# A change to a kernel

A Trainium2 kernel in raw Bass. Each change is traced through the code before it is run; then its result is given, and at the end why.

## The inputs

From the reference program:

~~~python
D_MODEL = 1024
BATCH = 1
SEQ = 256
DEPTH = 2
N_MIXERS = 2
N_MAMBA = (DEPTH + 1) // 2
N_MOBA = DEPTH // 2
SSM_EXPAND = 2
SSM_D_INNER = SSM_EXPAND * D_MODEL
SSM_HEAD_DIM = 64
SSM_HEADS = SSM_D_INNER // SSM_HEAD_DIM
SSM_GROUPS = 8
SSM_HEADS_PER_GROUP = SSM_HEADS // SSM_GROUPS
SSM_STATE = 128
SSM_CONV = 4
SSM_CHUNK = 256
SSM_CONV_DIM = SSM_D_INNER + 2 * SSM_GROUPS * SSM_STATE
SSM_IN_DIM = SSM_D_INNER + SSM_CONV_DIM + SSM_HEADS
ATTN_HEAD_DIM = 64
ATTN_HEADS = D_MODEL // ATTN_HEAD_DIM
MOBA_BLOCK = 256
MOBA_TOPK = 3
MOBA_Q_CHUNK = 16
ALIBI_MAX_BIAS = 8.0
D_FF = 2816
RMS_EPS = 1e-6
N_A_LAYERS = (DEPTH + 1) // 2
N_B_LAYERS = DEPTH // 2
Q_BLOCK = 128
SB_HEADS = 16
SB_HEAD_DIM = D_MODEL // SB_HEADS
DSA_HEADS = 16
DSA_LATENT = 128
DSA_V_DIM = D_MODEL // DSA_HEADS
IDX_HEADS = 8
IDX_DIM = 64
TOPK_MAX = 256
DSA_IN = DSA_HEADS * DSA_LATENT + DSA_LATENT + IDX_HEADS * IDX_DIM + IDX_DIM + IDX_HEADS
NUM_BUCKETS = 32
MAX_DISTANCE = 128
CONV_W = 3
def setup_inputs(seed=0):
    out = dict(first_inputs(seed))
    for name, value in second_inputs(seed + 1).items():
        if name != "x":
            out[name + "_2"] = value
    return out
def setup_inputs(seed=0):
    import zlib
    import numpy as np
    out = dict(_drawn_inputs(seed))
    spreads = {}
    factors = {'ssm_conv_b': 6.287,
     'ssm_d': 5.198,
     'ssm_norm_w': 3.286,
     'ada_b_2': 3.425,
     'norm_mix_2': 3.035,
     'norm_ffn_2': 2.69,
     'dsa_q_norm_2': 8.0,
     'dsa_k_norm_2': 8.0,
     'ffn_conv_b_2': 8.0}
    for name, (base, spread) in spreads.items():
        noise = np.random.default_rng([zlib.crc32(name.encode()), seed]).standard_normal(out[name].shape)
        drawn = base * np.exp(spread * noise) if base else spread * noise
        out[name] = __import__('jax').numpy.asarray(drawn.astype(out[name].dtype))
    for name, factor in factors.items():
        out[name] = (out[name] * factor).astype(out[name].dtype)
    return out
~~~

## The kernel

This version passes the check below. Parts that the changes do not touch are left out, as marked.

~~~python
from contextlib import ExitStack
import numpy as np
import concourse.bass as bass
from concourse import mybir
F32 = mybir.dt.float32
F32R = mybir.dt.float32r
BF16 = mybir.dt.bfloat16
ALU = mybir.AluOpType
ACT = mybir.ActivationFunctionType
AX = mybir.AxisListType
P = 128
T = 256
D = 1024
KT = D // P
# ... lines 15 to 22 stand in the diff
NEG = -1e30
GONE = -3e38
EXP_LN = "natural_log_exp_and_others"
SILU = "silu_and_others"
STAGES = ["ffn", "mamba", "ffn", "ffn", "moba", "ffn", "sb", "cffn", "dsa", "cffn"]
NJOB = len(STAGES)
RESCALED = 6
GROUP_HEADS = 4
GROUPS = {"ffn": NFB, "cffn": NFB, "mamba": 8, "moba": 4, "sb": 4, "dsa": 4}
NBLK = {"ffn": 3 * NFB, "cffn": 3 * NFB, "mamba": 32, "moba": 16, "sb": 16, "dsa": 15}
RING = {"ffn": 3, "cffn": 3, "mamba": 4, "moba": 4, "sb": 4, "dsa": 3}
# ... lines 34 to 36 left out
CONST_COLS = [("ones", P), ("tri", P), ("triL", P), ("ident", P),
              ("dist", 384), ("causal", 384), ("strict", P), ("slope8", 16), ("mod4", 4), ("gmask", 8), ("fold", P),
              ("onehot", 384)]
def offsets(cols):
    at, out = 0, {}
    for name, n in cols:
        out[name] = (at, n)
        at += n
    return out, at
PARAMS, NPARAM = offsets(PARAM_COLS)
CONSTS, NCONST = offsets(CONST_COLS)
def constants():
# ... lines 49 to 52 left out
    def put(name, v):
        at, n = CONSTS[name]
        out[:v.shape[0], at:at + n] = v
# ... lines 56 to 64 left out
    put("fold", p % 32 == c % 32)
# ... lines 66 to 70 left out
    nf = np.maximum(n, 1).astype(np.float32)
    large = 16 + (np.log(nf / np.float32(16)) / np.float32(np.log(8.0)) * np.float32(16)).astype(np.int32)
# ... lines 73 to 78 stand in the diff
        self.first = []
        self.slot, self.use = [], []
        used = [0] * NSLOT
        for kind in stages:
            self.first.append(len(self.slot))
# ... lines 84 to 91 left out
        for st, kind in enumerate(stages):
            for name, n in self.steps(st, kind).items():
                self.base.setdefault(name, {})[st] = total.get(name, 0)
                total[name] = total.get(name, 0) + n
# ... lines 96 to 102 left out
    def steps(self, st, kind):
# ... lines 104 to 108 left out
        if kind in ("ffn", "cffn"):
# ... lines 110 to 117 left out
        if kind in ("moba", "sb", "dsa"):
            out |= {"sc": 4 * g, "qev": g, "lg": 4 * g, "ptp": 4 * g, "ptc": 4 * g, "pv": 2 * g,
                    "ahi": 2 * g, "alo": 2 * g}
        if kind in ("moba", "sb"):
            out |= {"kev": g, "vev": g}
        if kind in ("moba", "dsa"):
# ... lines 124 to 131 left out
class Steps:
    def __init__(self, eng, plan, sems):
        self.eng, self.plan, self.sems = eng, plan, sems
        self.trips = 1
    def loop(self, a, b):
        self.trips = b - a
        with self.eng.Fori(a, b) as i:
            yield i
        self.trips = 1
    def inc(self, name, ins):
        ins.then_inc(self.sems[name], 1)
        self.plan.tally[name] = self.plan.tally.get(name, 0) + self.trips
        return ins
    def wait(self, name, st, i=0, a=0, b=0):
        v = self.plan.base[name][st] + b + 1
        v = i * a + v if a else v
        if isinstance(v, int) and v <= 0:
            return
        self.eng.wait_ge(self.sems[name], v)
    def block(self, st, i=0, a=0, b=0, it=None):
        plan, at = self.plan, self.plan.first[st] + b
        if it is None:
            g = at + i * a
            if g >= plan.nblk:
                return None
            return g, plan.slot[g], plan.use[g]
        g0 = at + it[0] * a
        for n in range(*it):
            g = at + n * a
            assert plan.slot[g] == plan.slot[g0] and plan.use[g] == plan.use[g0] + n - it[0]
        return i * a + at, plan.slot[g0], i + (plan.use[g0] - it[0])
def build(nc, weights, mods, params, consts, xin, out, stages=None):
    stages = stages or STAGES
    plan = Plan(stages)
    NST = len(stages)
    with ExitStack() as ctx:
        def sb(name, shape, dt=F32):
            return ctx.enter_context(nc.sbuf_tensor(name, shape, dt))
# ... lines 170 to 172 left out
        x = sb("x", [P, KT, T])
        h_hi = sb("h_hi", [P, KT, T], F32R)
# ... lines 175 to 184 stand in the diff
        con = sb("con", [P, NCONST])
        conb = sb("conb", [P, 4 * P + 384], BF16)
        ws_hi = sb("ws_hi", [P, 8 * 40], F32R)
# ... lines 188 to 194 stand in the diff
        a_hi = sb("a_hi", [P, 2, T], F32R)
        a_lo = sb("a_lo", [P, 2, T], F32R)
        z_hi, z_lo = h_hi[:, 0:2, :], h_lo[:, 0:2, :]
# ... lines 198 to 203 stand in the diff
        scratch = nc.dram_tensor("scratch", (16, 384), F32, kind="Internal").ap()
        biases = nc.dram_tensor("biases", (P, 16, T), F32, kind="Internal").ap()
        def sem(name):
            return ctx.enter_context(nc.semaphore("s_" + name))
        sems = {n: sem(n) for n in list(plan.total) + ["blk", "whi", "wlo", "macc", "const", "cact", "xst", "mo", "go", "gmods"]}
# ... lines 209 to 215 stand in the diff
            v = mix[:, off:off + n]
            if len(dims) == 2:
# ... lines 218 to 221 left out
        def par_(name, at=0, n=None):
            o, w = PARAMS[name]
            if isinstance(at, int):
                return par[:, o + at:o + at + (w if n is None else n)]
            return par[:, bass.ds(at + o, n)]
        def con_(name, rows=P):
            o, w = CONSTS[name]
            return con[0:rows, o:o + w]
# ... lines 230 to 235 left out
        rstd2 = mix[:, 2048:2304]
# ... lines 237 to 257 left out
        S = work[:, 0:1536].rearrange("p (h c) -> p h c", h=4)
# ... lines 259 to 268 left out
        latT, ki2 = mix[:, 2048:2304], mix[:, 3072:3328]
        R = view(4608, 2, 384)
        isc, wk = mix[:, 5376:5760], mix[:, 5760:6144]
        relS = mix[0:16, 3584:3968]
        qsq = [work[:, 1536:2048], mix[:, 4608:5120]]
        block = ctx.enter_context(nc.Block())
        @block.sync
        def _(eng):
            k = Steps(eng, plan, sems)
            for n in range(KT):
                if n >= 4:
                    eng.wait_ge(sems["mo"], n - 3)
                eng.dma_start(first_mod[n % 4], mods[n][:, 0:2048]).then_inc(s_mo[n % 4], 16)
                if n == KT - 2:
                    eng.dma_start(x[:, :, :], xin).then_inc(s_in, 16)
            eng.dma_start(con[:, :], consts).then_inc(s_con, 16)
            def load(st, i, a, b, it=None, wait=True):
                g, s, _ = k.block(st, i, a, b, it)
                if wait:
# ... lines 288 to 342 stand in the diff
            eng.dma_start(par[:, :], params).then_inc(s_par, 16)
            eng.wait_ge(s_par, 16)
            k.inc("cact", eng.activation(cact[:, :], par_("c"), ACT.Silu))
            def start():
                eng.wait_ge(s_con, 16)
                eng.activation(ident_b, con_("ident"), ACT.Copy)
                eng.activation(above_b, con_("triL"), ACT.Copy, scale=-NEG)
                m4 = con_("mod4", 64)
                eng.activation(sel[:, :].rearrange("p (h c) -> p h c", h=4), m4.unsqueeze(2).to_broadcast([64, 4, P]),
# ... lines 352 to 356 left out
            def gate_weights(rnd):
                if rnd:
                    eng.wait_ge(sems["go"], 4)
                else:
                    eng.wait_ge(sems["mo"], KT)
                for n in range(4):
                    eng.dma_start(gatew[:, n, :], mods[4 * rnd + n][:, 2048:3072]).then_inc(s_gate, 16)
# ... lines 364 to 376 left out
            def norm(st):
                eng.preload_act_table_set(EXP_LN)
                final = st == RESCALED
# ... lines 380 to 398 left out
            def ffn(st):
                def gate(i, a, b, loop):
                    split(st, i, a, b, loop)
                    eng.wait_ge(sems["blk"], k.block(st, i, a, b, loop)[0] + 1)
                    k.wait("mul", st, i, 1, -1)
                    k.inc("silu", eng.activation(sg, bank[4][:, :].rearrange("p (a t) -> p a t", a=2), ACT.Silu))
                def up(i, a, b, loop):
                    split(st, i, a, b, loop)
                def down(i, a, b, loop):
                    split(st, i, a, b, loop)
                    hi(i, a, b, loop)
                def hi(i, a, b, loop):
                    final = isinstance(i, int) and i == NFB - 1
                    if (a or b) and not final:
                        eng.wait_ge(sems["blk"], k.block(st, i, a, b, loop)[0] + 1)
# ... lines 414 to 418 left out
                begin = 1
                if st == 0:
# ... lines 421 to 425 left out
                    begin = GATE_AT + 1
# ... lines 427 to 436 left out
            def cffn(st):
# ... lines 438 to 450 left out
                def gate(i, a, b, loop):
                    split(st, i, a, b, loop)
                    eng.wait_ge(sems["blk"], k.block(st, i, a, b, loop)[0] + 1)
                    taps(i, 0)
                def up(i, a, b, loop):
                    split(st, i, a, b, loop)
                    k.wait("tap2", st, i, 2, 0)
                    k.inc("silu", eng.activation(sg, cg, ACT.Silu))
                    eng.wait_ge(sems["blk"], k.block(st, i, a, b, loop)[0] + 1)
                    taps(i, 1)
                def hi(i, a, b, loop):
                    final = isinstance(i, int) and i == NFB - 1
                    if (a or b) and not final:
                        eng.wait_ge(sems["blk"], k.block(st, i, a, b, loop)[0] + 1)
                    k.wait("mul", st, i, 1, 0)
                    k.inc("ahi", eng.activation(z_hi if final else a_hi[:, :, :], act, ACT.Copy))
                def down(i, a, b, loop):
                    split(st, i, a, b, loop)
                    hi(i, a, b, loop)
# ... lines 470 to 482 left out
            def done(st, i, a, b, loop):
                eng.wait_ge(sems["blk"], k.block(st, i, a, b, loop)[0] + 1)
            def mamba(st):
# ... lines 486 to 502 left out
                def decay(i, off, h):
# ... lines 504 to 507 left out
                    for c0, c1, tt in ((0, 256, 0), (256, 384, 1)):
                        at = i * 4 + (4 * off + h)
# ... lines 510 to 513 left out
                def body(i, loop, a, b):
                    more = not isinstance(i, int) or i > 0
                    split(st, i, a, b, loop)
                    done(st, i, a, b, loop)
                    conv(i, xc, bank[4], 0, lambda: (k.wait("xt", st, i, 1, -1), k.wait("dx", st, i, 1, -1)))
                    if more:
                        decay(i, -1, 2)
                        decay(i, -1, 3)
                    else:
                        timestep()
                    split(st, i, a, b + 1, loop)
                    k.wait("tap", st, i, 6, 2)
                    silu(i, 0, xc, xc)
                    done(st, i, a, b + 1, loop)
                    conv(i, bc, bank[5], 2, lambda: k.wait("cb", st, i, 1, -1))
                    split(st, i, a, b + 2, loop)
                    k.wait("tap", st, i, 6, 5)
                    silu(i, 1, bc, bc)
                    if more:
                        y_parts(i)
                    done(st, i, a, b + 2, loop)
                    k.wait("yz", st, i, 1, -1)
                    silu(i, 2, zc, bank[7][:, :].rearrange("p (a t) -> p a t", a=2))
                    if more:
                        split(st, i, a, b + 3, loop)
                    decay(i, 0, 0)
                    decay(i, 0, 1)
# ... lines 541 to 557 left out
            def heads(st, kind):
# ... lines 559 to 608 left out
                def load_bias(i):
                    if not isinstance(i, int) or i > 0:
                        k.wait("lg", st, i, 4, -1)
                    src = biases[:, 0:4, :] if isinstance(i, int) else biases[:, bass.ds(i * 4, 4), :]
                    eng.dma_start(bias, src).then_inc(s_bias, 16)
                def body(i, loop, a, b, more):
# ... lines 615 to 688 left out
            def sparse_front(st):
# ... lines 690 to 705 left out
                eng.dma_start(biases.rearrange("p h c -> h p c"),
                              bass.AP(scratch.tensor, 127, [[384, 16], [-1, P], [1, T]])).then_inc(s_rel, 16)
# ... lines 708 to 719 left out
            for st, kind in enumerate(stages):
                norm(st)
                if kind in ("ffn", "cffn"):
                    eng.preload_act_table_set(SILU)
                programs[kind](st)
        @block.vector
        def _(eng):
            k = Steps(eng, plan, sems)
# ... lines 728 to 731 left out
            def more_constants():
                eng.wait_ge(s_con, 16)
                eng.tensor_scalar(below_b, con_("tri"), 1.0, -NEG, ALU.subtract, ALU.mult).then_inc(sems["xst"], 1)
                eng.wait_ge(sems["const"], 1)
                eng.tensor_tensor(ws_lo[:, :], par_("wsmall"), ws_hi[:, :], ALU.subtract).then_inc(sems["xst"], 1)
            def split(st, i=0, a=0, b=0, it=None):
                blk = k.block(st, i, a, b + AHEAD, it)
                if blk is None:
                    return
# ... lines 741 to 759 stand in the diff
                    if n == 0:
                        ins = eng.tensor_scalar(gacc, gatew[:, 0, :], cact[:, 0:1], None, ALU.mult)
                    else:
                        eng.wait_ge(sems["go"], n)
                        ins = eng.scalar_tensor_tensor(out=gacc, in0=gatew[:, n % 4, :], scalar=cact[:, n:n + 1],
                                                       in1=gacc, op0=ALU.mult, op1=ALU.add)
                    ins.then_inc(sems["go"], 1)
                if rnd:
                    eng.wait_ge(sems["go"], KT)
                    eng.transpose(gtr, gacc).then_inc(sems["go"], 1)
                    eng.wait_ge(sems["go"], KT + 1)
                    eng.tensor_reduce(gfold, gtr.rearrange("p (b c) -> p b c", c=32), AX.X,
                                      ALU.add).then_inc(sems["go"], 1)
            def tiles(st, c0, c1, at):
                sums = bank[7][:, at:at + 4 * (c1 - c0)].rearrange("p (c j) -> p c j", j=4)
                for j in range(4):
                    r = slice(32 * j, 32 * j + 32)
                    ins = eng.tensor_tensor(modv[r, st, c0:c1], sums[r, :, j],
                                            par_("modb", 24 * st + c0, c1 - c0)[r, :], ALU.add)
                return ins
            def modulation(st):
                k.wait("mods", st)
# ... lines 782 to 787 left out
                eng.tensor_scalar(gs[:, st, :], mv[:, 8:16], 1.0, None, ALU.add).then_inc(sems["xst"], 1)
                eng.wait_ge(sems["xst"], 2 + 2 * st + 2)
                k.inc("modv", eng.tensor_tensor(gs[:, st, :], gs[:, st, :], par_("g", 8 * st, 8), ALU.mult))
            def norm(st):
                final = st == RESCALED
# ... lines 793 to 821 left out
            def residual(st):
# ... lines 823 to 832 left out
                for pair in range(4):
# ... lines 834 to 837 left out
                    else:
                        eng.wait_ge(sems["blk"], plan.first[st] + NBLK[stages[st]])
# ... lines 840 to 843 left out
                    for m in two:
                        if token:
                            k.wait("xr", st, b=m)
                        k.inc("xup", eng.scalar_tensor_tensor(
                            out=x[:, m, :], in0=work3[:, m, :] if token else acc(m),
                            scalar=modv[:, st, 16 + m:17 + m], in1=x[:, m, :], op0=ALU.mult, op1=ALU.add))
            def ffn(st):
                def gate(i, a, b, loop):
                    split(st, i, a, b, loop)
                def up(i, a, b, loop):
                    split(st, i, a, b, loop)
                    eng.wait_ge(sems["blk"], k.block(st, i, a, b, loop)[0] + 1)
                    k.wait("silu", st, i, 1, 0)
                    k.wait("alo", st, i, 1, -1)
                    k.inc("mul", eng.tensor_tensor(act, sg, bank[5][:, :].rearrange("p (a t) -> p a t", a=2),
                                                   ALU.mult))
                def lo(i):
                    final = isinstance(i, int) and i == NFB - 1
                    k.wait("ahi", st, i, 1, 0)
                    k.inc("alo", eng.tensor_tensor(z_lo if final else a_lo[:, :, :], act,
                                                   z_hi if final else a_hi[:, :, :], ALU.subtract))
                def down(i, a, b, loop):
                    split(st, i, a, b, loop)
                    lo(i)
# ... lines 868 to 898 stand in the diff
                    if isinstance(i, int):
                        return par_("fcw", ((ci * 44 + 2 * i + tile) * 4) + tap, 1)
                    return par_("fcw", i * 8 + (ci * 44 + tile) * 4 + tap, 1)
                def taps(i, up):
                    b, dst = bank[5 if up else 4], cu if up else cg
                    k.wait("cid", st, i, 2, up)
                    for tap, name in ((1, "tap1"), (0, "tap2")):
                        lag = 2 - tap
                        if tap == 0:
                            k.wait("tap1", st, i, 2, up)
                        for m in range(2):
                            ins = eng.scalar_tensor_tensor(
                                out=dst[:, m, lag:T], in0=b[:, m * T:(m + 1) * T - lag],
                                scalar=cw(i, 22 * up + m, tap), in1=dst[:, m, lag:T], op0=ALU.mult, op1=ALU.add)
                        k.inc(name, ins)
                def gate(i, a, b, loop):
                    split(st, i, a, b, loop)
                    taps(i, 0)
                def up(i, a, b, loop):
                    split(st, i, a, b, loop)
                    taps(i, 1)
                    k.wait("silu", st, i, 1, 0)
                    k.wait("alo", st, i, 1, -1)
                    k.wait("tap2", st, i, 2, 1)
                    k.inc("mul", eng.tensor_tensor(act, sg, cu, ALU.mult))
                def lo(i):
                    final = isinstance(i, int) and i == NFB - 1
                    k.wait("ahi", st, i, 1, 0)
                    k.inc("alo", eng.tensor_tensor(z_lo if final else a_lo[:, :, :], act,
                                                   z_hi if final else a_hi[:, :, :], ALU.subtract))
                def down(i, a, b, loop):
                    split(st, i, a, b, loop)
                    lo(i)
# ... lines 932 to 953 stand in the diff
                step = [0]
                def timestep():
                    k.wait("dtp", st)
                    def dt_step(ins, wait=True):
                        k.inc("dta", ins)
                        step[0] += 1
                        if wait:
                            k.wait("dta", st, b=step[0] - 1)
                    dt_step(eng.tensor_tensor(dv.rearrange("p (a h) -> p a h", a=2),
                                              bank[6][:, 0:64].rearrange("p (a h) -> p a h", a=2),
                                              par_("dtb").unsqueeze(1).to_broadcast([P, 2, 32]), ALU.add), False)
                    k.wait("dtx", st, b=1)
                    dt_step(eng.tensor_scalar(dw, de, 1.0, None, ALU.add))
# ... lines 967 to 969 left out
                    dt_step(eng.tensor_tensor(dw, dw, dm, ALU.add))
                    dt_step(eng.reciprocal(dw, dw))
                    dt_step(eng.tensor_tensor(dl, dl, dm, ALU.add))
                    dt_step(eng.tensor_tensor(dl, dl, dw, ALU.mult))
                    dt_step(eng.tensor_tensor(dl, dl, de, ALU.mult))
                    dt_step(eng.scalar_tensor_tensor(out=dtt, in0=dv, scalar=0.0, in1=dl, op0=ALU.max, op1=ALU.add))
# ... lines 976 to 1023 left out
                def y_squares(i):
# ... lines 1025 to 1027 left out
                    k.inc("yac", eng.tensor_tensor(sqa, sqa, sqt, ALU.add))
                def lo(i):
                    k.wait("ahi", st, i, 1, -1)
                    k.inc("alo", eng.tensor_tensor(a_lo[:, :, :], yn, a_hi[:, :, :], ALU.subtract))
                def group_rows(i):
# ... lines 1033 to 1039 stand in the diff
                    if more:
                        gate_z(i)
                        weigh(i, -1, 2)
                        weigh(i, -1, 3)
# ... lines 1044 to 1051 stand in the diff
                        group_rows(i)
                    if more:
                        y_parts(i)
# ... lines 1055 to 1060 left out
                    heads4 = dt3[:, :, 4 * i:4 * i + 4] if isinstance(i, int) else dt3[:, :, bass.ds(i * 4, 4)]
                    k.inc("xdt", eng.tensor_tensor(
                        xdt.rearrange("p a (h c) -> p a h c", h=4),
                        bank[4][:, :].rearrange("p (a h c) -> p a h c", a=2, h=4),
                        heads4.unsqueeze(3).to_broadcast([P, 2, 4, HD]), ALU.mult))
# ... lines 1066 to 1079 stand in the diff
                    weigh(i, 0, 0)
# ... lines 1081 to 1092 stand in the diff
                y_parts(n)
                lo(n)
                y_squares(n)
            def heads(st, kind):
                n = GROUPS[kind]
                scale = 0.125 if kind == "moba" else 1.0
                def softmax(i, h):
                    k.wait("sc", st, i, 4, h)
                    b = bank[4 + h]
                    if kind == "moba":
                        sl = CONSTS["slope8"][0]
                        col = con[:, sl + 4 * i + h:sl + 4 * i + h + 1] if isinstance(i, int) else \
                            con[:, bass.ds(i * 4 + (sl + h), 1)]
                        k.inc("lg", eng.scalar_tensor_tensor(out=S[:, h, :], in0=con_("dist"), scalar=col,
                                                             in1=b[:, 0:384], op0=ALU.mult, op1=ALU.add))
                    elif kind == "dsa":
                        if h == 0:
                            k.wait("qlr", st, i, 2, 1)
                            base = plan.base["lg"][st] // 4
# ... lines 1112 to 1126 left out
                def finish(i, h):
                    if kind == "sb":
                        k.wait("la", st, i, 4, h)
                        k.inc("lk", eng.scalar_tensor_tensor(out=LK[:, h, :], in0=S[:, h, :], scalar=0.0,
                                                             in1=LK[:, h, :], op0=ALU.max, op1=ALU.add))
                        k.wait("lk", st, i, 4, h)
                        for c in (0, 256):
                            ins = eng.tensor_tensor(LK[:, h, c:c + P], LK[:, h, c:c + P], con_("strict"), ALU.mult)
# ... lines 1135 to 1142 left out
                def out_lo(i, p):
                    k.wait("ahi", st, i, 2, p - 2)
# ... lines 1145 to 1176 stand in the diff
                    for h in range(4):
                        if h < 3:
                            softmax(i, h + 1)
                        finish(i, h)
# ... lines 1181 to 1194 stand in the diff
                arg(n, 2)
                arg(n, 3)
# ... lines 1197 to 1237 left out
            eng.wait_ge(sems["cact"], 1)
            for n in range(KT):
# ... lines 1240 to 1242 left out
                else:
                    eng.wait_ge(sems["mo"], n)
                    ins = eng.scalar_tensor_tensor(out=macc[:, 0:2048], in0=first_mod[n % 4], scalar=cact[:, n:n + 1],
                                                   in1=macc[:, 0:2048], op0=ALU.mult, op1=ALU.add)
                ins.then_inc(sems["mo"], 1)
# ... lines 1248 to 1259 left out
        def _(eng):
            k = Steps(eng, plan, sems)
            def begin(st, i, a, b, it):
                g, s, _ = k.block(st, i, a, b, it)
# ... lines 1264 to 1271 left out
            def gemm(dst, st, i=0, a=0, b=0, it=None, tokens=False, first=False):
# ... lines 1273 to 1287 left out
                else:
                    for m, part, d in both:
                        for kk in range(KT):
                            if tokens:
                                mm = three(d, h_hi[:, kk, part], h_lo[:, kk, part], hi[:, kk, :], lo[:, kk, :],
                                           kk == 0, kk == KT - 1)
                            else:
                                mm = three(d, hi[:, kk, part], lo[:, kk, part], h_hi[:, kk, :], h_lo[:, kk, :],
                                           kk == 0, kk == KT - 1)
                mm.then_inc(sems["blk"], 1)
            def gemm_out(st, i=0, a=0, b=0, it=None, ready=None):
                s, _, _ = begin(st, i, a, b, it)
                hi = w_hi[s][:, :].rearrange("p (k n) -> p k n", k=2)
                lo = w_lo[s][:, :].rearrange("p (k n) -> p k n", k=2)
                for kk in range(2):
                    ready(kk)
                    for m in range(KT):
                        part = slice(m * P, (m + 1) * P)
                        mm = three(acc(m), hi[:, kk, part], lo[:, kk, part], a_hi[:, kk, :], a_lo[:, kk, :],
                                   False, False, True)
                mm.then_inc(sems["blk"], 1)
            def modulation(st):
                k.wait("fold", st, b=3)
# ... lines 1311 to 1317 stand in the diff
                    for r in range(2 if final else 1):
                        k.wait("sq", st, b=(2 * m + r) if final else m)
                        mm = eng.matmul(bank[6][:, r * T:(r + 1) * T], con_("ones"), (sq2 if r else work3)[:, m, :],
# ... lines 1321 to 1323 left out
            def norm(st):
# ... lines 1325 to 1332 left out
                for n in range(4):
                    mm = eng.matmul(bank[n][:, :].rearrange("p (a c) -> p a c", a=4), ident_b,
                                    zero_b.unsqueeze(1).to_broadcast([P, 4, P]), start=True, stop=True)
                k.inc("zero", mm)
            def ffn(st):
                kind = stages[st]
                free4, per4, free5, per5 = ("silu", 1, "mul", 1) if kind == "ffn" else ("tap2", 2, "tap2", 2)
                def gate(i, a, b, loop, first=False):
                    if not first:
                        k.wait(free4, st, i, per4, -per4)
                    gemm(bank[4], st, i, a, b, loop, first=first)
                def up(i, a, b, loop, first=False):
                    if not first:
                        k.wait(free5, st, i, per5, -1)
                    gemm(bank[5], st, i, a, b, loop)
                def down(i, a, b, loop):
                    gemm_out(st, i, a, b, loop, lambda kk: k.wait("alo", st, i, 1, -1) if kk == 0 else None)
# ... lines 1350 to 1361 left out
            def last(st, ready):
                s, _, _ = begin(st, 0, 0, NBLK[stages[st]] - 1, None)
# ... lines 1364 to 1366 left out
                ffn = stages[st] in ("ffn", "cffn")
                ahi, alo = (z_hi, z_lo) if ffn else (a_hi, a_lo)
                more = st + 1 < NST
# ... lines 1370 to 1373 left out
                for pair in range(4):
                    if pair == 3 and more:
                        squares(st + 1, 0)
                    for m in (2 * pair, 2 * pair + 1):
                        part = slice(m * P, (m + 1) * P)
# ... lines 1379 to 1390 left out
            def mamba(st):
                def timestep():
                    k.wait("rstd", st)
                    for tt in range(2):
                        for kk in range(KT):
                            part = slice(tt * P, (tt + 1) * P)
# ... lines 1397 to 1449 left out
                def body(i, loop, a, b):
                    more = not isinstance(i, int) or i > 0
                    k.wait("xdt", st, i, 1, -1)
                    gemm(bank[4], st, i, a, b, loop, first=not more)
                    if more:
                        more_rows(i)
                    else:
                        timestep()
                    k.wait("cbs", st, i, 1, -1)
                    gemm(bank[5], st, i, a, b + 1, loop)
                    if more:
                        y_out(i)
                        k.wait("dec", st, i, 4, -1)
                    gemm(bank[7], st, i, a, b + 2, loop)
                    if not more:
                        cum()
                    parts(i)
                    if more:
                        gemm_out(st, i, a, b + 3, loop, lambda kk: k.wait("alo", st, i, 1, -1) if kk == 0 else None)
                    first_rows(i)
# ... lines 1470 to 1480 left out
            def heads(st, kind):
# ... lines 1482 to 1573 left out
                def body(i, loop, a, b, more):
                    k.wait("lg", st, i, 4, -4)
                    gemm(bank[4], st, i, a, b, loop, first=not more and kind != "dsa")
                    if more:
                        turn(i, 0)
                        turn(i, 1)
                    k.wait("lg", st, i, 4, -3)
                    gemm(bank[5], st, i, a, b + 1, loop)
                    if more:
                        k.wait("qev", st, i, 1, 0)
                        values(i, 0)
                        turn(i, 2)
                        turn(i, 3)
                    if kind == "dsa":
                        if more:
                            k.wait("qev2", st, i, 1, 0)
                            lift(i, 0)
                            values(i, 1)
                            lift(i, 1)
                    else:
                        k.wait("kev", st, i, 1, 0)
                        gemm(bank[5], st, i, a, b + 2, loop, tokens=True)
                        if more:
                            values(i, 1)
                    scores(i)
                    if more:
                        gemm_out(st, i, a, b + (2 if kind == "dsa" else 3), loop,
                                 lambda kk: k.wait("alo", st, i, 2, kk - 2))
# ... lines 1602 to 1623 left out
            def sparse_front(st):
                gemm(bank[4], st, b=0, first=True)
                k.wait("modv", st)
                for tt in range(2):
                    for kk in range(KT):
                        part, ws = slice(tt * P, (tt + 1) * P), slice(40 * kk + 32, 40 * kk + 40)
# ... lines 1630 to 1632 left out
                o, _ = PARAMS["relb"]
# ... lines 1634 to 1661 left out
def pack(inp):
# ... lines 1663 to 1677 left out
    def ffn(i, j):
        pipelined([wide(f["ffn_w_gate"][i, j]), wide(f["ffn_w_up"][i, j])], deep(f["ffn_w_down"][i, j]))
    def cffn(i):
# ... lines 1681 to 1706 left out
    mods = np.concatenate([f["mod_w"].reshape(6, D, 3 * D),
                           f["ada_w_2"].reshape(2, D, 2, 3 * D).transpose(0, 2, 1, 3).reshape(4, D, 3 * D)])
    mods = mods.reshape(NJOB * KT, P, 3 * D)
# ... lines 1710 to 1712 left out
    def put(name, v):
        at, n = PARAMS[name]
# ... lines 1715 to 1736 left out
    return {"weights": weights, "mods": np.ascontiguousarray(mods), "params": params, "consts": constants(),
            "xin": np.ascontiguousarray(xin)}
def kernel(**inputs):
# ... lines 1740 to 1746 stand in the diff
    r = _run(nc, [arrays], core_ids=[0])
    got = r.results[0]["out"]
    return np.ascontiguousarray(got.transpose(2, 1, 0).reshape(1, T, D))
~~~

## The check

Each version is built for the chip and then run in the instruction-level simulator with its race detector on. The run must end, and the outputs must be finite and agree with the reference within bounds. A version can fail by a data race, a semaphore race, a deadlock, NaN or inf, wrong values, a read of memory that it has not written, or a refusal by the build. The simulator fills memory that was never written with NaN and refuses most reads of bytes that still belong to an earlier tile.

## Change 1, to the kernel above

~~~diff
--- before.py
+++ after.py
@@ -15,8 +15,9 @@
 DFF = 2816
 HD = 64
 NFB = DFF // 256
-FOLD_AT = 8
 GATE_AT = 1
+MODS_OF = {0: (1, 2), 2: (3, 4), 3: (5, 6), 5: (7, 8), 7: (9,)}
+MODS_STEP = {"gate": 2, "up": 1, "down": 1}
 AHEAD = 2
 NSLOT = 4
 EPS = 1e-6
@@ -73,6 +74,13 @@
     bucket = np.where(n < 16, n, np.minimum(large, 31))
     put("onehot", np.arange(32)[:, None] == bucket[None, :])
     return out
+def mod_parts(st, n, step):
+    jobs = MODS_OF.get(st, ())
+    at = 4 * (n - (2 if st == 0 else 1)) + {"gate": 0, "up": 2, "down": 3}[step]
+    first = 16 * (jobs[0] - 1) if jobs else 0
+    return [first + q for q in range(at, at + MODS_STEP[step]) if at >= 0 and q < 16 * len(jobs)]
+def mod_folds(st, n):
+    return [j for k, j in enumerate(MODS_OF.get(st, ())) if n == 4 * k + (6 if st == 0 else 5)]
 class Plan:
     def __init__(self, stages):
         self.stages = stages
@@ -175,10 +183,11 @@
         h_lo = sb("h_lo", [P, KT, T], F32R)
         work = sb("work", [P, KT * T])
         work3 = work[:, :].rearrange("p (k t) -> p k t", k=KT)
-        modws = sb("modws", [P, 3072])
-        modw = [modws[:, 1536 * s:1536 * (s + 1)] for s in range(2)]
+        modws = sb("modws", [P, 6144])
+        modw = [modws[:, 1536 * s:1536 * (s + 1)] for s in range(4)]
         macc = sb("macc", [P, 3072])
-        folded = sb("folded", [P, 96])
+        folded3 = sb("folded3", [P, 3, 96])
+        folded = [folded3[:, n, :] for n in range(3)]
         modv = sb("modv", [P, NJOB, 24])
         gs = sb("gs", [P, NJOB, 8])
         par = sb("par", [P, NPARAM])
@@ -188,7 +197,6 @@
         ws_lo = sb("ws_lo", [P, 8 * 40], F32R)
         small = sb("small", [P, 4])
         cact = sb("cact", [P, NJOB * 8])
-        cj = sb("cj", [P, 8])[:, :]
         rstd = sb("rstd", [P, T])
         sel = sb("sel", [64, 512], F32R)
         acg = sb("acg", [64, 384], F32R)[:, :]
@@ -198,6 +206,8 @@
         mix = sb("mix", [P, 6144])
         first_mod = [mix[:, 2048 * n:2048 * n + 2048] for n in range(3)] + [modws[:, 0:2048]]
         gatew = mix[:, 2048:6144].rearrange("p (a n) -> p a n", a=4)
+        turned = [mix[:, 2048:3584], mix[:, 3584:5120]]
+        turned_first = [modws[:, 3072:4608], modws[:, 4608:6144]]
         gacc, gtr = work[:, 0:1024], work[:, 1024:2048]
         gfold = sb("gfold", [P, 32])[:, :]
         bank = [ctx.enter_context(nc.psum_tensor(f"bank{n}", [P, 512], F32)) for n in range(8)]
@@ -209,7 +219,7 @@
         s_raw = [sem(f"raw{s}") for s in range(NSLOT)]
         s_mo = [sem(f"mo{s}") for s in range(4)]
         s_gate = sem("gatew")
-        s_modw = [sem(f"modw{s}") for s in range(2)]
+        s_modw = [sem(f"modw{s}") for s in range(4)]
         s_in, s_par, s_con, s_out, s_rel, s_bias = (sem(n) for n in ("in", "par", "con", "out", "relst", "bias"))
         def view(off, *dims):
             n = int(np.prod(dims))
@@ -288,55 +298,33 @@
                     eng.wait_ge(sems["wlo"], g - 2)
                 src = weights[g] if it is None else weights[bass.ds(g, 1)].rearrange("a p n -> (a p) n")
                 eng.dma_start(raw[s][:, :], src).then_inc(s_raw[s], 16)
+            def load_mod(q):
+                if q < 4:
+                    eng.wait_ge(sems["fold"], 4)
+                else:
+                    eng.wait_ge(sems["macc"], q - 3)
+                half = q % 2
+                eng.dma_start(modw[q % 4], mods[KT + q // 2][:, half * 1536:(half + 1) * 1536]).then_inc(s_modw[q % 4], 16)
             for st, kind in enumerate(stages):
                 ring, n = RING[kind], NBLK[kind]
-                a = 0
-                if st == 0:
-                    for b in range(ring):
-                        load(st, 0, 0, b, wait=b >= 3)
-                    a = 1
-                for i in k.loop(a, n // ring):
-                    for b in range(ring):
-                        load(st, i, ring, b, (a, n // ring))
+                if kind in ("ffn", "cffn"):
+                    for b in range(2):
+                        load(st, 0, 0, b, wait=b >= 3 or st > 0)
+                    for i in range(1, NFB):
+                        for b, step in enumerate(("gate", "up", "down")):
+                            g = 3 * i - 1 + b
+                            load(st, 0, 0, g, wait=g >= 3 or st > 0)
+                            for q in mod_parts(st, i, step):
+                                load_mod(q)
+                    load(st, 0, 0, 3 * NFB - 1)
+                else:
+                    for i in k.loop(0, n // ring):
+                        for b in range(ring):
+                            load(st, i, ring, b, (0, n // ring))
             for m in range(KT):
                 eng.wait_ge(sems["xup"], plan.base["xup"][NST - 1] + m + 1)
                 eng.dma_start(out[:, m, :], x[:, m, :]).then_inc(s_out, 16)
             eng.wait_ge(s_out, 16 * KT)
-        @block.gpsimd
-        def _(eng):
-            k = Steps(eng, plan, sems)
-            def load(q, half):
-                src = mods[q] if isinstance(q, int) else mods[bass.ds(q, 1)].rearrange("a p n -> (a p) n")
-                eng.dma_start(modw[half], src[:, half * 1536:(half + 1) * 1536]).then_inc(s_modw[half], 16)
-            per = 1 + 2 + 4 * 7
-            def job(j):
-                j1, at = j - 1, 1
-                eng.wait_ge(sems["fold"], j * 4)
-                load(j * 8, 0)
-                load(j * 8, 1)
-                def step(ins):
-                    nonlocal at
-                    ins.then_inc(sems["macc"], 1)
-                    eng.wait_ge(sems["macc"], j1 * per + at)
-                    at += 1
-                src = cact[:, 8 * j:8 * j + 8] if isinstance(j, int) else cact[:, bass.ds(j * 8, 8)]
-                step(eng.tensor_copy(cj, src))
-                for n in range(8):
-                    for half in range(2):
-                        eng.wait_ge(s_modw[half], j1 * 128 + (n + 1) * 16)
-                        w, m = modw[half], macc[:, half * 1536:(half + 1) * 1536]
-                        c = cj[:, n:n + 1].to_broadcast([P, 1536])
-                        if n == 0:
-                            step(eng.tensor_tensor(m, w, c, ALU.mult))
-                        else:
-                            step(eng.tensor_tensor(w, w, c, ALU.mult))
-                            step(eng.tensor_tensor(m, m, w, ALU.add))
-                        if n < 7:
-                            load(j * 8 + (n + 1), half)
-            if NST > 1:
-                eng.wait_ge(sems["cact"], 1)
-                for j in k.loop(1, NST):
-                    job(j)
         @block.scalar
         def _(eng):
             k = Steps(eng, plan, sems)
@@ -741,19 +729,34 @@
                 g, s, _ = blk
                 eng.wait_ge(sems["whi"], g + 1)
                 eng.tensor_tensor(w_lo[s][:, :], raw[s][:, :], w_hi[s][:, :], ALU.subtract).then_inc(sems["wlo"], 1)
-            def fold(st, n):
-                if st >= NST:
-                    return
+            def fold(j, n):
                 if n == 0:
-                    eng.wait_ge(sems["macc"] if st else sems["mo"], 31 * st or KT)
-                half, w = n // 2, 1536 if st else 1024
+                    eng.wait_ge(sems["macc"] if j else sems["mo"], 16 * j or KT)
+                half, w = n % 2, 1536 if j else 1024
+                flat = (turned if j else turned_first)[half][:, 0:w]
                 c, f = slice(w * half, w * half + w), slice(w // 32 * half, w // 32 * (half + 1))
-                if n % 2 == 0:
-                    k.inc("fold", eng.transpose(modws[:, c], macc[:, c]))
+                if n < 2:
+                    k.inc("fold", eng.transpose(flat, macc[:, c]))
                 else:
-                    k.wait("fold", st, b=n - 1)
-                    k.inc("fold", eng.tensor_reduce(folded[:, f], modws[:, c].rearrange("p (b c) -> p b c", c=32),
-                                                    AX.X, ALU.add))
+                    k.wait("fold", j, b=n - 2)
+                    k.inc("fold", eng.tensor_reduce(folded[j % 3][:, f],
+                                                    flat.rearrange("p (b c) -> p b c", c=32), AX.X, ALU.add))
+            def gather(st, n, step):
+                if step == "gate":
+                    for j in mod_folds(st, n):
+                        for part in range(4):
+                            fold(j, part)
+                for q in mod_parts(st, n, step):
+                    m, c = macc[:, 1536 * (q % 2):1536 * (q % 2 + 1)], cact[:, KT + q // 2:KT + q // 2 + 1]
+                    eng.wait_ge(s_modw[q % 4], 16 * (q // 4) + 16)
+                    if q % 16 < 2:
+                        k.wait("fold", q // 16, b=q % 2)
+                        ins = eng.tensor_scalar(m, modw[q % 4], c, None, ALU.mult)
+                    else:
+                        eng.wait_ge(sems["macc"], q - 1)
+                        ins = eng.scalar_tensor_tensor(out=m, in0=modw[q % 4], scalar=c, in1=m,
+                                                       op0=ALU.mult, op1=ALU.add)
+                    ins.then_inc(sems["macc"], 1)
             def first_gate(rnd):
                 eng.wait_ge(s_gate, 64 * (rnd + 1))
                 for n in range(4 * rnd, 4 * rnd + 4):
@@ -868,31 +871,15 @@
                 gate(0, 0, 0, None)
                 up(0, 0, 1, None)
                 lo(0)
-                begin = 1
-                if st == 0:
-                    for n in range(1, GATE_AT + 5):
-                        gate(n, 3, -1, None)
-                        up(n, 3, 0, None)
-                        if n in (GATE_AT, GATE_AT + 4):
-                            first_gate((n - GATE_AT) // 4)
-                        down(n, 3, 1, None)
-                    begin = GATE_AT + 5
-                for i in k.loop(begin, FOLD_AT):
-                    part = (begin, FOLD_AT)
-                    gate(i, 3, -1, part)
-                    up(i, 3, 0, part)
-                    down(i, 3, 1, part)
-                for n in range(FOLD_AT, NFB):
-                    steps = (0, 1, 2, 3) if n == FOLD_AT else ()
+                for n in range(1, NFB):
                     gate(n, 3, -1, None)
-                    for step in steps[:2]:
-                        fold(st + 1, step)
+                    gather(st, n, "gate")
                     up(n, 3, 0, None)
-                    for step in steps[2:3]:
-                        fold(st + 1, step)
+                    gather(st, n, "up")
+                    if st == 0 and n in (GATE_AT, GATE_AT + 4):
+                        first_gate((n - GATE_AT) // 4)
                     down(n, 3, 1, None)
-                    for step in steps[3:]:
-                        fold(st + 1, step)
+                    gather(st, n, "down")
             def cffn(st):
                 ci = sum(1 for z in stages[:st] if z == "cffn")
                 def cw(i, tile, tap):
@@ -932,22 +919,13 @@
                 gate(0, 0, 0, None)
                 up(0, 0, 1, None)
                 lo(0)
-                for i in k.loop(1, FOLD_AT):
-                    part = (1, FOLD_AT)
-                    gate(i, 3, -1, part)
-                    up(i, 3, 0, part)
-                    down(i, 3, 1, part)
-                for n in range(FOLD_AT, NFB):
-                    steps = (0, 1, 2, 3) if n == FOLD_AT else ()
+                for n in range(1, NFB):
                     gate(n, 3, -1, None)
-                    for step in steps[:2]:
-                        fold(st + 1, step)
+                    gather(st, n, "gate")
                     up(n, 3, 0, None)
-                    for step in steps[2:3]:
-                        fold(st + 1, step)
+                    gather(st, n, "up")
                     down(n, 3, 1, None)
-                    for step in steps[3:]:
-                        fold(st + 1, step)
+                    gather(st, n, "down")
             def mamba(st):
                 two = dict(a=2)
                 k.inc("sq0", eng.memset(sqa, 0.0))
@@ -1033,7 +1011,7 @@
                     gm = CONSTS["gmask"][0]
                     col = con[0:64, gm + i:gm + i + 1] if isinstance(i, int) else con[0:64, bass.ds(i + gm, 1)]
                     k.inc("acg", eng.tensor_scalar(acg, acT, col, None, ALU.mult))
-                def body(i, loop, a, b, final=False):
+                def body(i, loop, a, b):
                     more = not isinstance(i, int) or i > 0
                     split(st, i, a, b, loop)
                     taps(i, 0, xc, bank[4])
@@ -1044,8 +1022,6 @@
                     else:
                         timestep()
                     split(st, i, a, b + 1, loop)
-                    if final:
-                        fold(st + 1, 0)
                     taps(i, 1, bc, bank[5])
                     if more:
                         k.wait("br", st, i, 4, -1)
@@ -1066,14 +1042,9 @@
                     k.wait("cb", st, i, 1, 0)
                     k.inc("cbs", eng.tensor_copy(cbs, bank[5][:, 0:384]))
                     split(st, i, a, b + 2, loop)
-                    if final:
-                        fold(st + 1, 1)
                     if more:
                         y_squares(i)
                         split(st, i, a, b + 3, loop)
-                    if final:
-                        fold(st + 1, 2)
-                        fold(st + 1, 3)
                     for m in range(2):
                         ins = eng.tensor_scalar(dx[:, m, :], xc[:, m, :], par_("dskip", i * 2 + m, 1), None, ALU.mult)
                     k.inc("dx", ins)
@@ -1081,12 +1052,8 @@
                     weigh(i, 0, 1)
                 n = GROUPS["mamba"]
                 body(0, None, 0, 0)
-                at = n - 3
-                for i in k.loop(1, at):
-                    body(i, (1, at), 4, -1)
-                body(at, None, 4, -1, True)
-                for i in k.loop(at + 1, n):
-                    body(i, (at + 1, n), 4, -1)
+                for i in k.loop(1, n):
+                    body(i, (1, n), 4, -1)
                 gate_z(n)
                 weigh(n, -1, 2)
                 weigh(n, -1, 3)
@@ -1145,32 +1112,23 @@
                     b = bank[5 if kind == "dsa" else 4]
                     k.inc("alo", eng.tensor_tensor(a_lo[:, p, :], b[:, p * T:(p + 1) * T], a_hi[:, p, :],
                                                    ALU.subtract))
-                def body(i, loop, a, b, more, final=False):
+                def body(i, loop, a, b, more):
                     split(st, i, a, b, loop)
-                    if final:
-                        fold(st + 1, 0)
-                        fold(st + 1, 1)
                     split(st, i, a, b + 1, loop)
                     if more:
                         arg(i, 0)
                         arg(i, 1)
-                    if final:
-                        fold(st + 1, 2)
                     if kind == "dsa":
                         if more:
                             out_lo(i, 0)
                             out_lo(i, 1)
                             split(st, i, a, b + 2, loop)
-                            if final:
-                                fold(st + 1, 3)
                     else:
                         split(st, i, a, b + 2, loop)
                         if more:
                             out_lo(i, 0)
                             arg(i, 2)
                             arg(i, 3)
-                            if final:
-                                fold(st + 1, 3)
                             out_lo(i, 1)
                             split(st, i, a, b + 3, loop)
                     softmax(i, 0)
@@ -1181,14 +1139,12 @@
                 if kind == "dsa":
                     sparse_front(st)
                     body(0, None, 0, 3, False)
-                    for i in k.loop(1, n - 1):
-                        body(i, (1, n - 1), 3, 2, True)
-                    body(n - 1, None, 3, 2, True, True)
+                    for i in k.loop(1, n):
+                        body(i, (1, n), 3, 2, True)
                 else:
                     body(0, None, 0, 0, False)
-                    for i in k.loop(1, n - 1):
-                        body(i, (1, n - 1), 4, -1, True)
-                    body(n - 1, None, 4, -1, True, True)
+                    for i in k.loop(1, n):
+                        body(i, (1, n), 4, -1, True)
                 arg(n, 0)
                 arg(n, 1)
                 out_lo(n, 0)
@@ -1311,7 +1267,7 @@
                 if st:
                     k.wait("modv", st - 1)
                 w = 96 if st else 64
-                k.inc("mods", eng.matmul(bank[7][:, 0:w], con_("fold"), folded[:, 0:w], start=True, stop=True))
+                k.inc("mods", eng.matmul(bank[7][:, 0:w], con_("fold"), folded[st % 3][:, 0:w], start=True, stop=True))
             def squares(st, pair):
                 final = st == RESCALED
                 for m in (2 * pair, 2 * pair + 1):
@@ -1740,7 +1696,7 @@
     import concourse.bacc as _bacc
     from concourse.bass_utils import run_bass_kernel_spmd as _run
     arrays = pack(inputs)
-    nc = _bacc.Bacc("TRN2", target_bir_lowering=False, num_devices=1)
+    nc = _bacc.Bacc("TRN2", target_bir_lowering=False, num_devices=1, dynamic_dma_scratch_size=1024)
     args = [nc.dram_tensor(n, a.shape, F32, kind="ExternalInput").ap() for n, a in arrays.items()]
     out = nc.dram_tensor("out", (P, KT, T), F32, kind="ExternalOutput").ap()
     build(nc, *args, out)
~~~

### Trace

1. The diff in order.
   - Constants: `FOLD_AT` goes; `MODS_OF`, `MODS_STEP`, `mod_parts` and `mod_folds` arrive.
   - Buffers: `modws` grows to 6144 columns (four `modw` slots), `folded` becomes three rows, `cj` goes, and `turned` (mix 2048:5120) and `turned_first` (modws 3072:6144) are new. `s_modw` becomes four semaphores.
   - Sync: ffn and cffn loads are unrolled with `load_mod` between them; the gpsimd block goes.
   - Vector: `fold` is reordered; `gather` is new; the ffn/cffn loops are unrolled; the folds leave mamba and heads, whose loops merge.
   - PE: the modulation matmul reads `folded[st % 3]`. Bacc gets `dynamic_dma_scratch_size=1024`.

2. Coverage of the parts. Stage 0 has jobs (1, 2), so q runs 0..31. At n=2: gate 0,1, up 2, down 3; n=5: 12..15; n=9: 28..31; at n=10, at=32 and the list is empty. Stage 2 starts at 32 for n=1 and ends at 63 for n=8. Stage 7 has job 9, q=128..143 for n=1..4. Jobs 1 to 9 are all covered. Part q reads `mods[KT + q//2]` and `cact[:, KT + q//2]`; for q=17 both give 16, job 2 row 0, half 1. The indices agree.

3. Block loads. An ffn loads 0,1, then 3i-1, 3i, 3i+1 for i=1..10 (2..31), then 32: 33 blocks in order. In stage 0 blocks 0..2 skip the wait and block 3 waits for wlo >= 1. This is the old spacing of three.

4. Can Sync's new waits hang? At vector step g, `split` needs block g+2, and Sync issues it after the mod parts of step g+1. Part q waits for macc >= q-3, meaning part q-4 is consumed. For a gate at row i, q=4c needs 4c-4, consumed at gate i-1, which is vector step g-2 when gate i is step g+1. Up and down sit three steps apart likewise. Parts q<4 wait for `fold` >= 4, and the stage-0 folds feed modulation before the ffn blocks. The order is free of a cycle.

5. Slot reuse. q=4 overwrites modw[0] after macc >= 1, which part 0 posts. Vector waits for `16 * (q // 4) + 16`: 16 for q=0, 32 for q=4, 576 for q=143. The Trainium skill's DMA page warns that two DMAs in flight on one semaphore can fill each other's count. Here slot s has its own semaphore, and its next DMA is issued only after the earlier data was awaited and consumed. q=0..3 overlap first_mod[3] (0:2048) and turned_first (3072:6144); both were read before fold reached 4.

6. The accumulator. Part q waits for macc >= q-1, which is part q-2, the same half. Fold j waits for 16*j: job 1 waits 16, after part 15. q=16 waits for fold >= 5 (half 0 transposed) and q=17 for fold >= 6. Suspicion: q=0 writes macc[0:1536], yet its fold wait is for fold >= 1, while job 0's second transpose reads 1024:2048. Vector passed `k.wait("mods", 0)` earlier, and the PE matmul behind it waited for fold b=3, so all four fold steps were complete. Closed.

7. Fold order. Steps are T0, T1, R0, R1; R0 waits b=0 and R1 b=1. Each job makes four increments, jobs are folded in order 1..9 (n=6,10 in stage 0; n=5,9 later), and PE waits b=3. Job 2's transpose over `turned[0]` waits for macc >= 32; that increment comes from a Vector instruction behind job 1's reduces, and the Trainium skill's PSUM page calls the VectorE queue strict FIFO, with engine increments fired at completion. Base values assume fold is four per stage; that line is left out, but the removed `31 * st` form also called four steps per stage.

8. `turned` in mix. In stage 0 `gatew` covers mix 2048:6144. Round 1 is consumed by `first_gate(1)` at n=5, whose end waits for go >= KT, after `s_gate` reached 128. Job 1's transpose is at n=6, later. The ffn's `sg` and `act` must already avoid gatew's columns while n=1..5 runs. `cg` and `cu` of the cffn are defined in left-out lines, so their distance from 2048:5120 is not visible. `rstd2` (2048:2304) belongs to stage 6 and is written after stage 5's fold at n=9. Mamba and attention data in mix is dead by then: residual waits for the last blk before the next ffn.

9. `folded` rows. Job 3 writes row 0 in stage 2, last read at modulation(0). Job 4 takes row 1 (read by 1), job 5 row 2 in stage 3 (read by 2), job 6 row 0 at n=9 of stage 3 (read by modulation(3), earlier), job 8 row 2 in stage 5 (read by 5), job 9 row 0 in stage 7 (read by 6). Each read precedes its overwrite, and Vector waits for that stage's mods.

10. Merged loops and `block`'s assertion. Mamba's last split reaches first+32, which the old (6, 8) range reached too. Moba over (1, 4) now includes first+16, the next ffn's block 0; its series is first+8, +12, +16. The dsa series is 9, 12, 15, again the next stage's block 0. With ring 4 or 3, earlier members are slot 0, and the old mamba range asserted that an ffn's block 0 continues slot 0. The allocator's lines are left out, but use then rises by one. The softmax and weight indices already had dynamic forms for i=1,2.

11. Space. Growth is 3072*4 + 192*4 - 32 = 13,024 bytes per partition; the scratch falls from 16,384 to 1,024, freeing 15,360. The net falls. With gpsimd gone, the visible DMAs come from Sync and Scalar, whose HWDGE uses no SBUF ring per the Trainium skill's DMA page. Operands of `scalar_tensor_tensor` are SBUF fp32 starting at partition 0, so no quadrant mismatch arises.

12. Weighing. No printed line yields a fault. The riskiest new access is the transpose into mix at stage 0, n=6, over gatew; the wait for go >= KT inside `first_gate(1)` closes it. What remains are unseen placements of `cg` and `cu` and the slot allocator. The forecast is a pass.

Verdict before the run: it passes the check (chance of passing: 84 in 100).

### Result

The version passed the check. It also gave the right result on a Trainium2 chip.

## Why change 1 passed

A near version failed with a data race:

~~~text
RaceCondition: Single-core race (core 0)
WRITE(mix) without proper synchronization with prior op READ(mix) which is DVE instruction #15, but this WRITE is only synchronized with DVE instructions through #12. The current op is SDMA packets on HWDGE queue of Activation (qActDynamicHW) engines 0,1,2,3,4,5,6,7,8,9,10,11,12,13,14,15 (#1 on engine 0).
Prior Instruction I-2838 : DVE TensorReduce wait:S[s_fold]>=1 out=[dt.float32@folded3_set:[[288, 128], [1, 32]]] in=[dt.float32@mix_set+2048:[[6144, 128], [32, 32], [1, 32]]] op=AluOpType.add axis=AxisListType.X  update:S[s_fold]++1
[cut]
~~~

From that version to this one:

~~~diff
--- before.py
+++ after.py
@@ -208,4 +208,5 @@
         gatew = mix[:, 2048:6144].rearrange("p (a n) -> p a n", a=4)
         turned = [mix[:, 2048:3584], mix[:, 3584:5120]]
+        turned_first = [modws[:, 3072:4608], modws[:, 4608:6144]]
         gacc, gtr = work[:, 0:1024], work[:, 1024:2048]
         gfold = sb("gfold", [P, 32])[:, :]
@@ -733,12 +734,12 @@
                     eng.wait_ge(sems["macc"] if j else sems["mo"], 16 * j or KT)
                 half, w = n % 2, 1536 if j else 1024
+                flat = (turned if j else turned_first)[half][:, 0:w]
                 c, f = slice(w * half, w * half + w), slice(w // 32 * half, w // 32 * (half + 1))
                 if n < 2:
-                    k.inc("fold", eng.transpose(turned[half][:, 0:w], macc[:, c]))
+                    k.inc("fold", eng.transpose(flat, macc[:, c]))
                 else:
                     k.wait("fold", j, b=n - 2)
                     k.inc("fold", eng.tensor_reduce(folded[j % 3][:, f],
-                                                    turned[half][:, 0:w].rearrange("p (b c) -> p b c", c=32),
-                                                    AX.X, ALU.add))
+                                                    flat.rearrange("p (b c) -> p b c", c=32), AX.X, ALU.add))
             def gather(st, n, step):
                 if step == "gate":
~~~

The easiest place to break is the fold of job 0. Activation's `gate_weights` starts round 0 after only `eng.wait_ge(sems["mo"], KT)`, and its four DMAs fill `gatew`, which is mix 2048:6144. Vector's `fold(0, n)` starts on the same `mo` value, so nothing orders its scratch against those DMAs.

The near version put that scratch in `turned`. Its message names the pair: the TensorReduce reading `mix_set+2048` (32 by 32, so columns 2048:3072) as DVE instruction #15, and the Activation-queue DMA writing mix, ordered with DVE only through #12. The #0 slot of `gatew` is those same columns.

Here `flat = (turned if j else turned_first)[half][:, 0:w]` moves job 0 to modws 3072:4096 and 4608:5632. That memory becomes `modw[2]` and `modw[3]`, but `load_mod` holds q < 4 until `eng.wait_ge(sems["fold"], 4)`, after both reduces. `first_mod[3]`, modws 0:2048, does not overlap it.

Later jobs may use `turned`. The first, job 1 at n = 6, follows `first_gate(1)` at n = 5, which waited for `s_gate` 128 and for `go` at KT. The rule, that a DMA write needs a wait covering the last reader on another engine, comes from the message and the code's waits.

The trace in hindsight. Steps 5 and 8 carried the forecast. Step 5 closes `turned_first` against the first parts, and step 8 closes job 1 against `gatew`. Neither asks why job 0 has its own scratch. Step 12 calls job 1's transpose "the riskiest new access", while the near run shows that job 0's fold against round 0 of `gatew` is where one changed line breaks it. So the reasons close the real risk only in part.

No step states a falsehood.

Step 8 left `cg` and `cu` open, step 10 the slot allocator, and step 7 the fold base values; all rest on left-out lines. The pass reports no fault from them in the simulator, and the chip run gave the right result.

To carry over. When a change moves scratch into memory that another engine's DMA fills, take the first use separately and check that the DMA's own wait covers the last reader, since waits that protect later uses may not yet apply.
